# A change to a kernel

A Trainium2 kernel in raw Bass. Each change is traced through the code before it is run; then its result is given, and at the end why.

## The inputs

From the reference program:

~~~python
D_MODEL = 1024
BATCH = 1
SEQ = 512
DEPTH = 2
DEC_BATCH = 8
DEC_SEQ = 1
PAST_LEN = 1024
PAGE_SIZE = 128
HEAD_DIM = 64
ROT_DIM = HEAD_DIM // 4
ROPE_THETA = 500000.0
NSA_HEADS = 8
NSA_GROUPS = 2
NSA_HPG = NSA_HEADS // NSA_GROUPS
CMP_STRIDE = 16
CMP_BLOCK = 2 * CMP_STRIDE
SEL_BLOCK = 64
TOP_N = 16
WINDOW = 512
SB_HEADS = 4
FOX_HEADS = 4
FORGET_BIAS_INIT = 3.0
Q_BLOCK = 128
NSA_W = NSA_HEADS * HEAD_DIM
NSA_KV_W = NSA_GROUPS * HEAD_DIM
SB_W = SB_HEADS * HEAD_DIM
FOX_W = FOX_HEADS * HEAD_DIM
N_IN = NSA_W + 6 * NSA_KV_W + 3 * NSA_HEADS + 3 * SB_W + 3 * FOX_W + FOX_HEADS + 3 * D_MODEL
D_FF = ((8 * D_MODEL + 3 * 256 - 1) // (3 * 256)) * 256
SEL_FORCE_SCORE = 1.0e4
NEG_INF = -1.0e30
RMS_EPS = 1e-6
kernel_name = 'nsa_stickbreak_fox_hybrid_step'
~~~

The reference program's inputs, by name, type and shape:

~~~text
x_prompt: float32 [1, 512, 1024]
x_sample: float32 [8, 1, 1024]
cache_nsa_cmp_kv: float32 [2, 80, 128, 2, 2, 64]
cache_nsa_sel_kv: float32 [2, 80, 128, 2, 2, 64]
cache_sb_kv: float32 [2, 80, 128, 2, 4, 64]
cache_fox_kv: float32 [2, 80, 128, 2, 4, 64]
cache_fox_logf: float32 [2, 80, 128, 4]
state_nsa_win_kv: float32 [2, 8, 512, 2, 2, 64]
page_table: int32 [8, 8]
norm_mix_g: float32 [2, 1024]
norm_ffn_g: float32 [2, 1024]
norm_final_g: float32 [1024]
w_in: float32 [2, 1024, 5916]
b_forget: float32 [2, 4]
cmp_pos: float32 [2, 32, 64]
w_cmp_k: float32 [2, 2048, 64]
w_cmp_v: float32 [2, 2048, 64]
w_up_nsa: float32 [2, 512, 1024]
w_up_sb: float32 [2, 256, 1024]
w_up_fox: float32 [2, 256, 1024]
w_out: float32 [2, 1024, 1024]
w_ffn_gate: float32 [2, 1024, 2816]
w_ffn_up: float32 [2, 1024, 2816]
w_ffn_down: float32 [2, 2816, 1024]
~~~

## The kernel

This version passes the check below. Parts that the changes do not touch are left out, as marked.

~~~python
import concourse.bass as bass
from concourse import mybir
from contextlib import ExitStack
import numpy as np
P = 128
D = 1024
KD = D // P
SEQ, NS = 512, 8
T = SEQ + NS
H2 = T // 2
TT = SEQ // P
DEPTH = 2
PAST, PAGE = 1024, 128
NPG = PAST // PAGE
NPOOL = NS * NPG * 5 // 4
DH = 64
G = 2
STRIDE, CBLK = 16, 32
NCP = SEQ // STRIDE - 1
NCS = PAST // STRIDE - 1
NBLK = PAST // 64
WIN = 512
# ... lines 23 to 28 left out
CMPK, CMPV, SELK, SELV, WINK, WINV, SBQ, SBK, SBV, FXQ, FXK, FXV = 4, 5, 6, 7, 8, 9, 10, 12, 14, 16, 18, 20
NT = 22
QTILES = (0, 1, 2, 3, SBQ, SBQ + 1, FXQ, FXQ + 1)
ROPE = (0, 1, 2, 3, CMPK, SELK, WINK)
NAT = (CMPK, CMPV, SELK, SELV, WINK, WINV, SBK, SBK + 1, SBV, SBV + 1, FXK, FXK + 1, FXV, FXV + 1)
STORED = (("cmp", 0, 2), ("sel", 2, 2), ("win", 4, 2), ("sb", 6, 4), ("fox", 10, 4))
NATV = (SELV, WINV, SBV, SBV + 1, FXV, FXV + 1)
NATK = tuple(t for t in NAT if t not in NATV)
# ... lines 37 to 49 left out
RING = 3
NCH = len(CHUNKS)
assert NCH % RING == 0
UNITS = ([("cmp", b, h) for b in range(NS) for h in range(2)] + [("selk", b, 0) for b in range(NS)]
# ... lines 54 to 57 left out
USLOTS = 6
# ... lines 59 to 62 left out
PAIRS = [("nsa", t) for t in range(4)] + [("fox", 0), ("fox", 1)]
SOFT = [(p, br) for p in range(4) for br in ("cmp", "sel", "win")] + [(4, "fox"), (5, "fox")]
ITEMS = [(u, i) for u in range(len(SOFT)) for i in range(TT)]
TURNS = [(u, j) for u in UNITS[2 * NS:NKU] for j in range(KSTEPS[u[0]])]
# ... lines 67 to 72 left out
CMPT = 4 * NS
def in_order():
    dec = [("sc", 0), ("sc", 1), ("sc", 2)]
    last = {u[0]: n for n, (u, j) in enumerate(TURNS) if u[0][0] != "p"}
# ... lines 77 to 102 left out
    for a, b in ((parts[:cutoff], dec), (parts[cutoff:], val)):
        k = 0
        weight = [3 if p[0] in ("stick", "behind", "stick_v") else 1 for p in a]
        for n, p in enumerate(a):
# ... lines 107 to 112 left out
SCORE_OF = {n: k for k, n in enumerate(n for n, (u, j) in enumerate(TURNS) if u[0][0] != "p" and u[0] != "lf")}
class Layer:
    def __init__(self, more):
        self.more = more
def w_dmas(ch):
    return {"cmp": 2, "up": 4, "ffn": 2}.get(ch[0], {("in", 0): 8, ("in", 2): 2}.get(ch, 1))
def u_dmas(u):
    return {"cmp": 4, "selk": 8, "selv": 8, "wink": 1, "winv": 1}.get(u[0], 4)
def layer_counts():
    items = len(ITEMS)
    ksteps = CMPT + len(TURNS)
    c = dict(sq_ready=2 * KD, sq_used=2 * KD, rs_ready=2, h_ready=2 * KD, x_upd=2 * KD,
             proj_ps=NT, proj_ev=NT, rot_ps=len(ROPE), rope_done=len(ROPE), nat_ps=len(NAT), nat_ev=len(NAT),
# ... lines 126 to 132 stand in the diff
             smm=sum(KSTEPS[u[0]] for u in UNITS[:NKU] if u[0] in ("selk", "wink", "fxk", "sbk")),
             sc_ps=1, sc_nm=1, sc_exp=1, sc_p=1, pg_ps=1, drop=1, snew=3, s_ev=4, s_nm=3, s_exp=3, s_p=3,
             zt_ps=1, z_abs=1, z_sp=1, zc_ps=1, z_w=1, z_sum=1, dg=3,
             v_used=NU - NKU, acc_up=NS, so_ps=1, so_ev=1,
             mt_ps=56, mt_ev=48, mul=24, u_ready=8, ffn_g=NF, ffn_s=NF, ffn_u=NF, hid=NF, down_ps=8)
    return c
def build(nc, A, out):
    f32, bf16, i32 = mybir.dt.float32, mybir.dt.bfloat16, mybir.dt.int32
    ALU, ACT, AX = mybir.AluOpType, mybir.ActivationFunctionType, mybir.AxisListType
    PER = layer_counts()
    ctx = ExitStack()
    with ctx:
        def sb(name, shape, dt=f32):
            return ctx.enter_context(nc.sbuf_tensor(name, shape, dt))
        xT = sb("xT", [P, KD, T])
        hT = sb("hT", [P, KD, T])
        PT = sb("PT", [P, NT, T])
        ring = sb("ring", [P, RING, 4096])
# ... lines 151 to 169 left out
        bfb = sb("bfb", [P, DEPTH, 4])
        gam = sb("gam", [P, 2 * DEPTH + 1, KD])
        ncum = sb("ncum", [4, SEQ])
# ... lines 173 to 179 stand in the diff
        rr = sb("rr", [P, 2, 2])
        vnew = sb("vnew", [NS, len(NATV), P])
        pc = sb("pc", [64, 64])
        pgb = sb("pgb", [64, 72])
        s1 = sb("s1", [64, 32])
# ... lines 185 to 191 stand in the diff
            n = int(np.prod(shape))
            v = arena[:, at:at + n]
            if len(shape) == 1:
# ... lines 195 to 207 stand in the diff
        SS, PTs, SW, PTw = ar(0, 1025), ar(1028, NPG, 64), ar(1544, 513), ar(2060, 4, 64)
        SF, PTf = ar(2320, 1025), ar(3348, NPG, 32)
        za, zsp, zw = ar(3604, 256), ar(3860, 256), ar(4116, NPG, 32)
        acc = ar(0, 256)
        ZS = arena[64:96, 0:1024]
        LFP = ar(4880, 512)[0:NS * NPG]
        KT = ar(5396, 2, 512)
        sg = [vnat[:, :, :, :].rearrange("p a b c -> p (a b c)")[:, i * T:(i + 1) * T] for i in range(2)]
        dg = ar(4372, 3, 64)[0:64]
        DM, pcT, t17 = ar(4564, 160)[0:NS], ar(4724, 64)[0:64], ar(4788, 4, 20)[0:64]
        UP = ar(0, 12, T)
        fs = ar(0, 2, T)
        def C(name, rows=P):
            a, n = CONST[name]
            return cst[0:rows, a:a + n]
# ... lines 223 to 228 left out
        sems = {}
        for name in list(PER) + ["const_in", "const_ok", "xt_ps", "xt_in", "y_ps", "y_ev", "y_dma", "win_dma", "pg_in",
                                 "post_ps", "dve_chain", "act_chain", "init_z"] \
                + [f"w{i}" for i in range(RING)] + [f"u{i}" for i in range(USLOTS)]:
            sems[name] = ctx.enter_context(nc.semaphore(name))
        CREDIT = {"down_ps": PER["down_ps"], "v_used": PER["v_used"]}
        BASE = {"x_upd": KD}
        regs = {}
        def in_layers(eng, l):
# ... lines 238 to 240 left out
            return Layer(0)
        def count(eng, l, per, n):
            if not isinstance(l, Layer):
# ... lines 244 to 248 left out
        def at(eng, name, l, n):
            assert n >= 1, name
            return count(eng, l, PER[name], n + CREDIT.get(name, 0) + BASE.get(name, 0))
        def apart(eng):
            value = regs[eng.engine]["value"]
            eng.reg_add(value, value, 1)
            eng.reg_mul(value, value, 2)
# ... lines 256 to 262 stand in the diff
                             "down": lambda: ("down_ps", 2 * ch[1] + ch[2] + 1)}[k]()
        chunk_read[2] = ("gate_ps", 1)
        w_at, cnt = [], [0] * RING
        for n, ch in enumerate(CHUNKS):
            cnt[n % RING] += 16 * w_dmas(ch)
# ... lines 268 to 270 left out
        for n, u in enumerate(UNITS):
# ... lines 272 to 276 left out
        for n, u in enumerate(UNITS):
            if n < 2 * NS:
                unit_read.append(("kt_ps", 8 * (n // 4) + 4 + n % 4 + 1))
            elif n < NKU:
                unit_read.append(("kt_ps", CMPT + TURN_OF[u, KSTEPS[u[0]] - 1] + 1))
            else:
                unit_read.append(("v_used", n - NKU + 1))
        def weights_in(eng, l, ch):
            n = CHUNKS.index(ch)
            eng.wait_ge(sems[f"w{n % RING}"], count(eng, l, w_per[n % RING], w_at[n]))
            return ring[:, n % RING, :]
        def unit_in(eng, l, u):
            n = UNITS.index(u)
            eng.wait_ge(sems[f"u{n % USLOTS}"], count(eng, l, u_per[n % USLOTS], u_at[n]))
            return units[:, n % USLOTS, :]
# ... lines 292 to 297 left out
        def _(sp):
            dma = sp.dma_start
            dma(cst[:, :], A["consts"][:, 0:NKEEP]).then_inc(sems["const_in"], 16)
            dma(hT[:, :, :].rearrange("p a b -> p (a b)")[:, 0:NCONST - NKEEP], A["consts"][:, NKEEP:NCONST]).then_inc(sems["const_in"], 16)
            dma(ar(0, TT, D), A["x_prompt"][0].rearrange("(t p) d -> p t d", p=P)).then_inc(sems["const_in"], 16)
            dma(ar(TT * D, D)[0:NS], A["x_sample"].rearrange("b s d -> (b s) d")).then_inc(sems["const_in"], 16)
            with nc.allow_non_contiguous_dma(reason="norm gains and biases: a few kilobytes, once"):
                for i in range(DEPTH):
# ... lines 306 to 320 stand in the diff
                if n in (BEHIND, BEHIND + 1):
                    sp.wait_ge(sems["sb_pv"], at(sp, "sb_pv", Layer(0), 4))
                sp.wait_ge(sems[chunk_read[m][0]], at(sp, chunk_read[m][0], Layer(0 if n >= RING else -1), chunk_read[m][1]))
                slot, sem = ring[:, n % RING, :], sems[f"w{n % RING}"]
                w_in = A["w_in"][l].rearrange("(k p) n -> p k n", p=P)
                def put(at, k, cols, src):
                    dma(slot[:, at:at + k * cols].rearrange("p (k n) -> p k n", k=k), src).then_inc(sem, 16)
                if ch == ("in", 0):
                    for g in range(G):
                        for t in range(4):
                            dst = slot.rearrange("p (k t g d) -> p k t g d", k=KD, g=G, d=DH)[:, :, t, g, :]
                            dma(dst, w_in[:, :, g * 256 + t * DH:g * 256 + (t + 1) * DH]).then_inc(sem, 16)
                elif ch == ("in", 2):
                    v = slot.rearrange("p (k n) -> p k n", k=KD)
                    dma(v[:, :, 0:280], w_in[:, :, 1024:1304]).then_inc(sem, 16)
                    dma(v[:, :, 280:284], w_in[:, :, 2840:2844]).then_inc(sem, 16)
                elif ch[0] == "in":
# ... lines 338 to 344 stand in the diff
                elif ch[0] == "up":
                    cs = slice(ch[1] * 512, ch[1] * 512 + 512)
                    for g in range(G):
                        dst = slot[g * DH:(g + 1) * DH, 0:2048].rearrange("d (t n) -> d t n", t=4)
                        src = A["w_up_nsa"][l].rearrange("(g t d) n -> g d t n", g=G, t=4)[g][:, :, cs]
                        dma(dst, src).then_inc(sem, 16)
                    dst = slot[:, 2048:3072].rearrange("p (k n) -> p k n", k=2)
                    dma(dst, A["w_up_sb"][l].rearrange("(k p) n -> p k n", p=P)[:, :, cs]).then_inc(sem, 16)
                    dst = slot[:, 3072:4096].rearrange("p (k n) -> p k n", k=2)
                    dma(dst, A["w_up_fox"][l].rearrange("(k p) n -> p k n", p=P)[:, :, cs]).then_inc(sem, 16)
                elif ch[0] == "out":
                    put(0, KD, 512, A["w_out"][l].rearrange("(k p) n -> p k n", p=P)[:, :, ch[1] * 512:ch[1] * 512 + 512])
                elif ch[0] == "ffn":
                    for j, w in enumerate(("w_ffn_gate", "w_ffn_up")):
                        put(j * 2048, KD, 256, A[w][l].rearrange("(k p) n -> p k n", p=P)[:, :, ch[1] * 256:ch[1] * 256 + 256])
                else:
                    put(0, NF // 2, 256, A["w_ffn_down"][l].rearrange("(h k p) n -> h p k n", h=2, p=P)[ch[2]][:, :, ch[1] * 256:ch[1] * 256 + 256])
            page_regs = [sp.alloc_register(f"pages{i}") for i in range(NS * NPG // 2)]
            page_reg = sp.alloc_register("page")
            held = set()
            def load_unit(l, n):
                kind, b, h = UNITS[n]
                m = n - USLOTS
                src = unit_read[m] if m >= 0 else unit_read[last_in[n % USLOTS]]
                slot, sem = units[:, n % USLOTS, :], sems[f"u{n % USLOTS}"]
                def page(i):
                    (sp.reg_div if i % 2 else sp.reg_mod)(page_reg, page_regs[i // 2], NPOOL)
                    return sp.snap(page_reg, min_val=0, max_val=NPOOL - 1)
                def pages_known(first, n):
                    for k in range(first // 2, (first + n) // 2):
                        if k not in held:
                            held.add(k)
                            sp.reg_load(page_regs[k], pgt[0:1, 2 * k:2 * k + 1])
                            sp.reg_load(page_reg, pgt[0:1, 2 * k + 1:2 * k + 2])
                            sp.reg_mul(page_reg, page_reg, NPOOL)
                            sp.reg_add(page_regs[k], page_regs[k], page_reg)
                def rows(name):
                    a = A[name]
                    spec = "l n r t h d -> (l n) r (t h d)" if len(a.shape) == 6 else "l n r h -> (l n) (r h)"
                    return a.rearrange(spec)
                def free():
                    sp.wait_ge(sems[src[0]], at(sp, src[0], Layer(0 if m >= 0 else -1), src[1]))
                if kind == "fxk" and h == 1:
                    first = page(b * NPG)
                    if b == 0:
                        sp.wait_ge(sems["cvs_ps"], at(sp, "cvs_ps", Layer(0), 2))
                    for i in range(b * NPG, (b + 1) * NPG):
                        pg = page(i) if i > b * NPG else first
                        dma(LFP[i:i + 1, :], rows("cache_fox_logf")[bass.ds(l * NPOOL + pg, 1)]).then_inc(sems["lf_in"], 16)
                if kind in ("wink", "winv"):
                    c0 = 0 if kind == "wink" else P
                    free()
                    w = A["state_nsa_win_kv"].rearrange("l b (j p) t h d -> (l b) p j (t h d)", p=P)
                    dma(slot[:, 0:512].rearrange("p (j c) -> p j c", j=4), w[l * NS + b][:, :, c0:c0 + P]).then_inc(sem, 16)
                else:
                    name, c0, cols = {"cmp": ("cache_nsa_cmp_kv", 0, 256), "selk": ("cache_nsa_sel_kv", 0, 128),
                                      "selv": ("cache_nsa_sel_kv", 128, 128), "fxk": ("cache_fox_kv", 0, 256),
                                      "fxv": ("cache_fox_kv", 256, 256), "sbk": ("cache_sb_kv", 0, 256),
                                      "sbv": ("cache_sb_kv", 256, 256)}[kind]
                    k = 1024 // cols
                    pages_known(b * NPG + h * k, k)
                    first = page(b * NPG + h * k)
# ... lines 407 to 412 stand in the diff
                dma(out["s_win"].rearrange("l b r t h d -> (l b) r (t h d)")[bass.ds(l * NS, NS), 0:WIN - 1],
                    A["state_nsa_win_kv"].rearrange("l b r t h d -> (l b) r (t h d)")[bass.ds(l * NS, NS), 1:WIN]).then_inc(sems["win_dma"], 16)
                for n in range(RING + 3):
                    load_chunk(l, n)
                for n in range(USLOTS):
# ... lines 418 to 425 stand in the diff
                    load_chunk(l, n)
            sp.wait_ge(sems["win_dma"], 16 * DEPTH)
        @block.tensor
        def _(pe):
            mm = nc.tensor.matmul
            def tp(o, i, n):
# ... lines 432 to 438 stand in the diff
                for t in range(TT):
# ... lines 440 to 446 stand in the diff
                for k in range(KD):
                    pe.wait_ge(sems["sq_ready"], at(pe, "sq_ready", l, w * KD + k + 1))
                    mm(ps[:, 0, 0:H2], C("ones")[:, 0:P], sq[:, k % 2, 0:H2], start=k == 0, stop=k == KD - 1)
                    mm(ps[:, 1, 0:H2], C("ones")[:, 0:P], sq[:, k % 2, H2:T], start=k == 0, stop=k == KD - 1).then_inc(sems["sq_used"], 1)
            def tile(b, pairs, before=lambda k: None):
                n = len(pairs)
                for k, (w, a) in enumerate(pairs):
# ... lines 454 to 457 left out
            def project(l):
                def post(i):
                    pe.wait_ge(sems["proj_ev"], at(pe, "proj_ev", l, i + 1))
                    if i in ROPE:
# ... lines 462 to 466 left out
                        mm(ps[:, 4, 0:H2], rot, PT[:, i, 0:H2], start=True, stop=True)
                        mm(ps[:, 5, 0:H2], rot, PT[:, i, H2:T], start=True, stop=True).then_inc(sems["rot_ps"], 1)
# ... lines 469 to 479 left out
                for i in range(NT):
# ... lines 481 to 490 left out
                    last.then_inc(sems["proj_ps"], 1)
                    if i == WINV:
# ... lines 493 to 496 left out
                        for k in range(KD):
                            last = mm(ps[0:NS, 4, 264:292], hT[:, k, SEQ:T], w[:, k, 256:284], start=k == 0, stop=k == KD - 1)
# ... lines 499 to 503 left out
                post(NT - 1)
                nat(NT - 2)
                nat(NT - 1)
                for n, i in enumerate(NAT):
                    last = tp(ps[0:NS, n // 4, n % 4 * P:(n % 4 + 1) * P], PT[:, i, SEQ:T], P)
                last.then_inc(sems["new_ps"], 1)
            def cumulate(l):
# ... lines 511 to 513 left out
                for t in range(TT):
                    last = mm(ps[0:4, 4, t * P:SEQ], lfn[:, t, :], cum_fwd[:, 0:SEQ - t * P], start=t == 0, stop=True, skip_group_check=True)
                last.then_inc(sems["cum_ps"], 1)
            def compress(l):
                cumulate(l)
                def turned(q, kv):
# ... lines 520 to 548 stand in the diff
                    compressed(q, 0)
                    if q < 3:
                        turned(q + 1, 0)
                    compressed(q, 1)
                    if q < 3:
                        turned(q + 1, 1)
                    pe.wait_ge(sems["cs_ev"], at(pe, "cs_ev", l, 2 * q + 2))
                    if q == 0:
                        pe.wait_ge(sems["ck_ev"], at(pe, "ck_ev", l, 1))
                        tp(ps[0:NCP, 1, 0:P], ckP[:, 1, 0:NCP], P).then_inc(sems["cvt_ps"], 1)
                    if q == 2:
                        pe.wait_ge(sems["cvs_ev"], at(pe, "cvs_ev", l, 1))
                    apart(pe)
                    for i in range(2):
                        bb = 2 * (q % 2) + i
                        last = tp(ps[0:NCS, 0, bb * P:(bb + 1) * P], cvT[:, i, :], P)
                    if q % 2:
                        last.then_inc(sems["cvs_ps"], 1)
            def heads(idx):
                kind, t = PAIRS[idx]
                return t if kind == "nsa" else FXQ + t
            def scores(l, n):
# ... lines 571 to 575 left out
                for hh in range(2):
                    r = slice(hh * DH, (hh + 1) * DH)
# ... lines 578 to 668 left out
            def turn_s(l, n):
                u, j = TURNS[n]
                if u[0] == "lf":
                    pe.wait_ge(sems["lf_in"], at(pe, "lf_in", l, PER["lf_in"]))
# ... lines 673 to 679 left out
                pe.wait_ge(sems["kt_ev"], at(pe, "kt_ev", l, CMPT + n))
# ... lines 681 to 708 left out
                last.then_inc(sems["kt_ps"], 1)
            def score_s(l, n):
# ... lines 711 to 713 left out
                kind, b, h = u
                pe.wait_ge(sems["kt_ev"], at(pe, "kt_ev", l, CMPT + n + 1))
# ... lines 716 to 728 left out
            def news(l, c):
# ... lines 730 to 733 left out
                if c == 2:
                    pe.wait_ge(sems["kt_ev"], at(pe, "kt_ev", l, CMPT + TURN_OF[("lf",), 0] + 1))
# ... lines 736 to 763 left out
            def value_s(l, n):
                kind, b, h = UNITS[n]
                sk = dict(stop=True, skip_group_check=True)
                if n == NKU:
                    pe.wait_ge(sems["kt_ev"], at(pe, "kt_ev", l, CMPT + len(TURNS)))
# ... lines 769 to 785 left out
                else:
                    s = s.rearrange("p (j c) -> p j c", j=4)
                    p, rows = (PTf, slice(64, 96)) if kind == "fxv" else (zw, slice(96, 128))
# ... lines 789 to 791 left out
            def attend(l):
                pe.wait_ge(sems["cum_ev"], at(pe, "cum_ev", l, 1))
                pe.wait_ge(sems["cvt_ev"], at(pe, "cvt_ev", l, 1))
                pe.wait_ge(sems["cvs_ev"], at(pe, "cvs_ev", l, 2))
# ... lines 796 to 810 left out
            def merge(l):
# ... lines 812 to 830 left out
                for hf in range(2):
                    w = weights_in(pe, l, ("out", hf)).rearrange("p (k n) -> p k n", k=KD)
                    for c in range(4):
# ... lines 834 to 839 left out
                        tile(2 * (n % 4), [(w[:, k, c * P:(c + 1) * P], PT[:, UT[k], :]) for k in range(KD)]).then_inc(sems["mt_ps"], 1)
# ... lines 841 to 874 left out
            for k in range(KD):
                pe.wait_ge(sems["h_ready"], at(pe, "h_ready", DEPTH, k + 1))
# ... lines 877 to 880 left out
                tp(ps[0:NS, 5 + 2 * (k % 2), 0:P], hT[:, k, SEQ:T], P).then_inc(sems["y_ps"], 1)
        @block.scalar
        def _(act):
            fn = nc.scalar.activation
            act.wait_ge(sems["const_ok"], 1)
            act.wait_ge(sems["init_z"], 2)
            def norm(l, w):
                for k in range(KD):
                    act.wait_ge(sems["x_upd"], at(act, "x_upd", l, k + 1)) if w else act.wait_ge(sems["x_upd"], count(act, l, PER["x_upd"], k + 1))
                    if k >= 2:
                        act.wait_ge(sems["sq_used"], at(act, "sq_used", l, w * KD + k - 1))
                    fn(sq[:, k % 2, :], xT[:, k, :], ACT.Square).then_inc(sems["sq_ready"], 1)
                act.wait_ge(sems["sq_used"], at(act, "sq_used", l, (w + 1) * KD))
                fn(half(rs), pair(0), ACT.Sqrt, bias=epsb[:, 0:1], scale=1.0 / D).then_inc(sems["rs_ready"], 1)
            def project(l):
                rows = lambda a: a.rearrange("p (t c) -> p t c", t=TT)
# ... lines 897 to 899 left out
                def store(n):
# ... lines 901 to 904 left out
                    dst = out["p_" + name].rearrange("l a (t p) k h d -> (l a) p t (k h d)", p=P)[dl[0]][:, :, c0:c0 + P]
                    act.dma_start(dst, src).then_inc(sems["out_dma"], 16)
                def store_new(name, n, w):
                    if name == "win":
                        dst = out["s_win"].rearrange("l b r k h d -> l b r (k h d)")[dl[0]][:, WIN - 1, :]
                    else:
                        dst = out["s_" + name].rearrange("l b s k h d -> l (b s) (k h d)")[dl[0]]
                    act.dma_start(dst, natS[0:NS, n:n + w, :].rearrange("p a b -> p (a b)")).then_inc(sems["out_dma"], 16)
                def gates():
                    act.wait_ge(sems["gate_ev"], at(act, "gate_ev", l, 1))
                    fn(gnat[:, :, 0:24], gnat[:, :, 0:24], ACT.Sigmoid)
                    fn(gsmp[:, 0:24], gsmp[:, 0:24], ACT.Sigmoid).then_inc(sems["gate_sig"], 1)
                    fn(lft[:, :, :], lfn[:, :, :], ACT.Abs)
                    fn(lfst[:, :], lfs[:, :], ACT.Abs).then_inc(sems["lf_abs"], 1)
                    act.wait_ge(sems["lf_abs"], at(act, "lf_abs", l, 1))
                    link(fn(lft[:, :, :], lft[:, :, :], ACT.Exp, scale=-1.0))
                    link(fn(lfst[:, :], lfst[:, :], ACT.Exp, scale=-1.0))
                    fn(lft[:, :, :], lft[:, :, :], ACT.Ln, bias=1.0)
                    fn(lfst[:, :], lfst[:, :], ACT.Ln, bias=1.0).then_inc(sems["lf_ln"], 1)
                stored = 0
                for i in range(NT):
                    act.wait_ge(sems["proj_ps"], at(act, "proj_ps", l, i + 1))
                    fn(half(PT[:, i, :]), pair(2 * (i % 2)), ACT.Copy, scale=SCALE if i in QTILES else 1.0).then_inc(sems["proj_ev"], 1)
# ... lines 928 to 943 left out
                    act.dma_start(g64[:, :], gsmp[:, 0:24]).then_inc(sems["sig_dma"], 16)
                    act.dma_start(l32[:, :], lfs[:, :]).then_inc(sems["sig_dma"], 16)
                act.wait_ge(sems["sig_dma"], at(act, "sig_dma", l, 32))
# ... lines 947 to 954 stand in the diff
                ins.then_inc(sems["act_chain"], 1)
                act.wait_ge(sems["act_chain"], count(act, layer[0], ACT_CHAIN, acts[0]))
            def exponentials(l, n):
                u, i = ITEMS[n]
                w = NCP if SOFT[u][1] == "cmp" else (i + 1) * P
# ... lines 960 to 962 left out
                for hh in range(2):
                    last = fn(Pb[:, n % 2, hh, 0:w], ps[:, hh, 0:w], ACT.Exp, bias=nm[:, n % 2, hh:hh + 1], accum_out=sm[:, n % 2, hh:hh + 1])
                last.then_inc(sems["exp_done"], 1)
            def turn(l, n, hh):
# ... lines 967 to 972 left out
                if SOFT[u][1] == "cmp":
                    fn(PTb[0:NCP, 0, 0, i * P:(i + 1) * P], ps[0:NCP, 2, 0:P], ACT.Copy).then_inc(sems["pt_ev_a"], 1)
                else:
                    fn(PTb[:, 0, 0:i + 1, i * P:(i + 1) * P], ps[:, 2, 0:(i + 1) * P].rearrange("p (j c) -> p j c", c=P), ACT.Copy
                       ).then_inc(sems["pt_ev_a"], 1)
            def values(l, u):
                idx, br = SOFT[u]
                if br in ("win", "fox"):
                    act.wait_ge(sems["pv_done"], at(act, "pv_done", l, u + 1))
                    fn(PT[:, idx if idx < 4 else FXQ + idx - 4, 0:SEQ], ps[:, 3, :], ACT.Copy).then_inc(sems["o_ev"], 1)
            zp = ps[:, 0:3, :].rearrange("p b c -> p (b c)")[:, 0:1280]
            def stick(l, hd):
# ... lines 985 to 991 left out
                fn(zt, zt, ACT.Ln, bias=1.0).then_inc(sems["sb_ln"], 1)
            def behind(l, hd):
# ... lines 994 to 996 left out
                fn(wb, zp, ACT.Exp).then_inc(sems["sb_w"], 1)
            def stick_v(l, hd):
                if hd % 2:
                    act.wait_ge(sems["sb_pv"], at(act, "sb_pv", l, hd + 1))
                    fn(PT[:, SBQ + hd // 2, 0:SEQ], ps[:, 3, :], ACT.Copy).then_inc(sems["o_ev"], 1)
            def sc(l, part):
                if part == 0:
                    act.wait_ge(sems["sc_nm"], at(act, "sc_nm", l, 1))
                    fn(pc[:, 0:NCS], ps[0:64, 5, 64:64 + NCS], ACT.Exp, bias=s1[:, 0:1], accum_out=s1[:, 1:2]).then_inc(sems["sc_exp"], 1)
            def soft(l, i):
                S, rows = ((SS, 64), (SW, 64), (SF, 32))[i]
                act.wait_ge(sems["s_nm"], at(act, "s_nm", l, i + 1))
                fn(S[0:rows], S[0:rows], ACT.Exp, bias=s1[0:rows, 4 + 4 * i:5 + 4 * i], accum_out=s1[0:rows, 5 + 4 * i:6 + 4 * i]).then_inc(sems["s_exp"], 1)
            def zs(l, part):
                if part == 1:
# ... lines 1012 to 1014 left out
                    fn(za, za, ACT.Ln, bias=1.0).then_inc(sems["z_abs"], 1)
                elif part == 3:
                    act.wait_ge(sems["z_sum"], at(act, "z_sum", l, 1))
                    fn(zw[:, :, :].rearrange("p j c -> p (j c)"), za, ACT.Exp).then_inc(sems["z_w"], 1)
# ... lines 1019 to 1022 left out
            def merge(l):
                for n in range(48):
                    act.wait_ge(sems["mt_ps"], at(act, "mt_ps", l, n + 1))
                    hf, m = n // 24, n % 24
                    if m < 12:
                        if n >= 24:
                            act.wait_ge(sems["u_ready"], at(act, "u_ready", l, 4))
                        fn(half(UP[:, m, :]), pair(2 * (n % 4)), ACT.Copy).then_inc(sems["mt_ev"], 1)
                    else:
# ... lines 1032 to 1034 left out
                        fn(half(sg[k % 2]), pair(2 * (n % 4)), ACT.Sigmoid).then_inc(sems["mt_ev"], 1)
            def ffn(l):
                for i in range(NF):
                    act.wait_ge(sems["ffn_g"], at(act, "ffn_g", l, i + 1))
                    if i >= 2:
                        act.wait_ge(sems["hid"], at(act, "hid", l, i - 1))
                    fn(half(fs[:, i % 2, :]), pair(2 * (i % 2)), ACT.Silu).then_inc(sems["ffn_s"], 1)
            with act.Fori(0, DEPTH) as i:
                dl[0] = i
# ... lines 1044 to 1049 stand in the diff
                ffn(l)
            assert acts[0] == ACT_CHAIN, acts
            norm(DEPTH, 0)
            act.wait_ge(sems["y_ev"], KD)
            act.dma_start(out["y_prompt"][0].rearrange("(t p) d -> p t d", p=P), PT[:, 0:8, :].rearrange("p a b -> p (a b)")[:, 0:4096]
                          .rearrange("p (t d) -> p t d", t=TT)).then_inc(sems["y_dma"], 16)
            act.dma_start(out["y_sample"].rearrange("b s d -> (b s) d"), PT[0:NS, 8:10, :].rearrange("p a b -> p (a b)")[:, 0:D]).then_inc(sems["y_dma"], 16)
            act.wait_ge(sems["y_dma"], 32)
            act.wait_ge(sems["out_dma"], DEPTH * PER["out_dma"])
        @block.gpsimd
# ... lines 1060 to 1070 stand in the diff
                    w = NCP if br == "cmp" else (i + 1) * P
                    pool.wait_ge(sems["rr_ready"], at(pool, "rr_ready", l, n + 1))
                    apart(pool)
                    for hh in range(2):
# ... lines 1075 to 1077 left out
                        else:
                            c = (idx + 4 * hh) * 3 + ("cmp", "sel", "win").index(br)
# ... lines 1080 to 1082 left out
        def _(dve):
            v = nc.vector
            chain, layer = [0], [0]
            def link(ins):
                chain[0] += 1
                ins.then_inc(sems["dve_chain"], 1)
                dve.wait_ge(sems["dve_chain"], count(dve, layer[0], DVE_CHAIN, chain[0]))
# ... lines 1090 to 1096 stand in the diff
            last.then_inc(sems["const_ok"], 1)
            for b in (qn[:, :, :], qs[:, :, :, :], qf[:, :, :, :], pc[:, :], pgb[:, :]):
                last = v.memset(b, 0.0)
            last.then_inc(sems["init_z"], 1)
            dve.wait_ge(sems["init_z"], 1)
            for k in range(KD):
                dve.wait_ge(sems["xt_ps"], k + 1)
# ... lines 1104 to 1110 stand in the diff
                link(v.reciprocal(rinv, rs))
                if w:
                    dve.wait_ge(sems["mt_ps"], at(dve, "mt_ps", l, 48))
                for k in range(KD):
                    v.scalar_tensor_tensor(hT[:, k, :], xT[:, k, :], g(k), rinv, ALU.mult, ALU.mult).then_inc(sems["h_ready"], 1)
            def project(l):
                def rope(i):
# ... lines 1118 to 1121 left out
                    link(v.tensor_tensor(PT[:, i, :], PT[:, i, :], C("cos"), ALU.mult))
                    v.tensor_tensor(PT[:, i, :], PT[:, i, :], ropet, ALU.add).then_inc(sems["rope_done"], 1)
                def nat(i):
                    n = NAT.index(i)
                    dve.wait_ge(sems["nat_ps"], at(dve, "nat_ps", l, n + 1))
                    dst = vnat[:, NATV.index(i), :, :].rearrange("p t c -> p (t c)") if i in NATV else knat[:, NATK.index(i), :]
                    v.tensor_copy(dst, ps[:, 6 + n % 2, :]).then_inc(sems["nat_ev"], 1)
                for i in range(NT + 2):
# ... lines 1130 to 1136 left out
                    if i < NT and i in ROPE:
# ... lines 1138 to 1146 left out
                for i, t in enumerate(NATV):
# ... lines 1148 to 1152 left out
                for g in range(G):
                    r = slice(g * DH, (g + 1) * DH)
                    dst = qn[r, :, :].rearrange("p b c -> p (b c)")
                    for t in range(4):
                        v.tensor_copy(dst[:, g * 4 + t:g * 4 + t + 72 * 7 + 1:72], PT[r, t, SEQ:T])
                    for f in range(2):
                        c = 2 * f + g
                        v.tensor_copy(qs[r, f, :, :].rearrange("p b c -> p (b c)")[:, c:c + 36 * 7 + 1:36], PT[r, SBQ + f, SEQ:T])
                        last = v.tensor_copy(qf[r, f, :, :].rearrange("p b c -> p (b c)")[:, c:c + 36 * 7 + 1:36], PT[r, FXQ + f, SEQ:T])
                last.then_inc(sems["q_ev"], 1)
                dve.wait_ge(sems["cum_ps"], at(dve, "cum_ps", l, 1))
                v.tensor_scalar(ncum[:, :], ps[0:4, 4, :], -1.0, None, ALU.mult).then_inc(sems["cum_ev"], 1)
            def compress(l):
                dve.wait_ge(sems["new_ready"], at(dve, "new_ready", l, 1))
                def turned(q, kv):
# ... lines 1168 to 1176 stand in the diff
                        if kv:
                            last.then_inc(sems["ck_ev"], 1)
                    v.tensor_scalar(cvT[:, :, :] if kv else ckT[:, 2 * q:2 * q + 2, :],
                                    ps[:, 4 + kv, 0:W_OWN].rearrange("p (b n) -> p b n", b=2)[:, :, 0:NCS], cbias[:, kv:kv + 1], None, ALU.add
                                    ).then_inc(sems["cs_ev"], 1)
                turned(0, 0)
                turned(0, 1)
                for q in range(4):
                    compressed(q, 0)
                    if q < 3:
                        turned(q + 1, 0)
                    compressed(q, 1)
                    if q < 3:
                        turned(q + 1, 1)
                    if q == 0:
                        dve.wait_ge(sems["cvt_ps"], at(dve, "cvt_ps", l, 1))
                        v.tensor_copy(cvP[0:NCP, :], ps[0:NCP, 1, 0:P]).then_inc(sems["cvt_ev"], 1)
                    if q % 2:
                        dve.wait_ge(sems["cvs_ps"], at(dve, "cvs_ps", l, q // 2 + 1))
                        v.tensor_copy(cvS[:, 2 * q - 2:2 * q + 2, :].rearrange("p b n -> p (b n)"), ps[0:NCS, 0, :]).then_inc(sems["cvs_ev"], 1)
            def scores(l, n):
                u, i = ITEMS[n]
                w = NCP if SOFT[u][1] == "cmp" else (i + 1) * P
# ... lines 1200 to 1253 left out
            def turn_s(l, n):
                u, j = TURNS[n]
                dve.wait_ge(sems["kt_ps"], at(dve, "kt_ps", l, CMPT + n + 1))
                bank = ps[:, 4, :]
                if u[0] == "lf":
                    for hh in range(4):
                        last = v.tensor_copy(LF[:, :, :, hh], bank[:, hh * 64:(hh + 1) * 64].rearrange("p (b j) -> p j b", b=NS))
                    last.then_inc(sems["kt_ev"], 1)
                elif u[0] == "p_cmp":
                    v.tensor_copy(pcT[0:NCS, :], ps[0:NCS, 4, 0:64]).then_inc(sems["kt_ev"], 1)
                elif u[0] == "p_sel":
                    v.tensor_copy(PTs[:, :, :].rearrange("p j c -> p (j c)"), bank).then_inc(sems["kt_ev"], 1)
                elif u[0] == "p_win":
                    v.tensor_copy(PTw[:, :, :].rearrange("p j c -> p (j c)"), bank[:, 0:256]).then_inc(sems["kt_ev"], 1)
                elif u[0] == "p_fox":
                    v.tensor_copy(PTf[:, :, :].rearrange("p j c -> p (j c)"), bank[:, 0:256]).then_inc(sems["kt_ev"], 1)
                elif u[0] == "p_new":
                    v.tensor_copy(DM[:, :], ps[0:NS, 4, 0:160]).then_inc(sems["kt_ev"], 1)
                else:
# ... lines 1273 to 1275 left out
                    v.tensor_copy(KT[:, m % 2, :], bank).then_inc(sems["kt_ev"], 1)
            SOFTS = ((SS, 64, 1024), (SW, 64, 512), (SF, 32, 1024))
            def soft(l, i):
                S, rows, n = SOFTS[i]
# ... lines 1280 to 1290 left out
                v.tensor_reduce(s1[0:rows, c:c + 1], S[0:rows], AX.X, ALU.max, negate=True).then_inc(sems["s_nm"], 1)
            def weigh_s(l, i):
                S, rows, n = SOFTS[i]
# ... lines 1294 to 1299 left out
                v.tensor_scalar(dg[0:rows, i, 0:rows], ident[0:rows, 0:rows], S[0:rows, n:n + 1], None, ALU.mult).then_inc(sems["dg"], 1)
# ... lines 1301 to 1310 left out
            def value_s(l, n):
                kind, b, h = UNITS[n]
# ... lines 1313 to 1354 left out
            def ffn(l):
                for i in range(NF):
                    dve.wait_ge(sems["ffn_s"], at(dve, "ffn_s", l, i + 1))
                    dve.wait_ge(sems["ffn_u"], at(dve, "ffn_u", l, i + 1))
                    v.tensor_tensor(half(PT[:, i, :]), half(fs[:, i % 2, :]), pair(4 + 2 * (i % 2)), ALU.mult).then_inc(sems["hid"], 1)
# ... lines 1360 to 1385 left out
def constants():
    t = np.zeros((P, NCONST), np.float32)
    def put(name, a):
        c, n = CONST[name]
        t[0:a.shape[0], c:c + n] = a.reshape(a.shape[0], n)
# ... lines 1391 to 1418 left out
    put("blk", np.tile(np.arange(1, NBLK - 1), (64, 1)).astype(np.float32))
# ... lines 1420 to 1446 left out
~~~

## The check

Each version is built for the chip and then run in the instruction-level simulator with its race detector on. The run must end, and the outputs must be finite and agree with the reference within bounds. A version can fail by a data race, a semaphore race, a deadlock, NaN or inf, wrong values, a read of memory that it has not written, or a refusal by the build. The simulator fills memory that was never written with NaN and refuses most reads of bytes that still belong to an earlier tile.

## Change 1, to the kernel above

~~~diff
--- before.py
+++ after.py
@@ -126,7 +126,7 @@
              new_ps=1, new_ev=1, gate_ps=1, gate_ev=1, gate_sig=1, lf_abs=1, lf_ln=1, lf_done=1, cum_ps=1, cum_ev=1,
              sig_dma=32, lf_in=16 * NS * NPG, out_dma=16 * (len(NAT) + len(STORED) + 2), q_ev=1, new_ready=1,
              kc_own=2, ck_ev=1, cvt_ps=1, cvt_ev=1,
-             kt_ps=ksteps, kt_ev=ksteps, cs_ps=8, cs_ev=8, cvs_ps=2, cvs_ev=2, wv_in=32, cmp_zero=2,
+             kt_ps=ksteps, kt_ev=ksteps, kt_ea=CMPT, cs_ps=16, cs_ev=8, cvs_ps=2, cvs_ev=2,
              s_ps=items, nm_ready=items, exp_done=items, rr_ready=items, p_scaled=items, pt_ps=2 * items,
              pt_ev_a=items, pt_ev_d=items, pv_done=len(SOFT), o_ev=8,
              sbz_ps=4, sb_ln=4, sb_sp=4, sbc_ps=4, sb_w=4, sb_pv=4,
@@ -173,7 +173,7 @@
         ckP = sb("ckP", [P, 2, 32])
         cvP = sb("cvP", [32, P])
         cbias = sb("cbias", [P, 2])
-        posT = sb("posT", [P, DEPTH, CBLK])
+        posT = sb("posT", [P, DEPTH, STRIDE])
         LF = sb("LF", [P, NPG, NS, 4])
         nm = sb("nm", [P, 2, 2])
         sm = sb("sm", [P, 2, 2])
@@ -185,7 +185,7 @@
         pgt = sb("pgt", [1, NS * NPG], i32)
         epsb = sb("epsb", [P, 1])
         gl = sb("gl", [P, 2, KD])
-        posL = sb("posL", [P, CBLK])
+        posL = sb("posL", [P, STRIDE])
         bfl = sb("bfl", [P, 4])
         ps = ctx.enter_context(nc.psum_tensor("ps", [P, 8, 512], f32))
         def ar(at, *shape):
@@ -195,13 +195,13 @@
                 return v
             names = "abcd"[:len(shape)]
             return v.rearrange(f"p ({' '.join(names)}) -> p {' '.join(names)}", **dict(zip(names, shape)))
-        posn = ar(5120, DEPTH, G, DH)[0:CBLK]
+        posn = ar(5120, DEPTH, P)[0:STRIDE]
         sq, rs, rinv = ar(0, 2, T), ar(2 * T, T), ar(3 * T, T)
         ropet, knat, natS = ar(0, T), ar(T, len(NATV) + 2, TT * P), ar(T + 7 * 512 + 512, len(NAT), P)
-        KC = ar(0, 2, 2 * PAST + SEQ + CBLK)
+        KC = ar(0, 2, G, PAST + SEQ // 2 + STRIDE)
         W_OWN, W_POS = 2 * PAST // STRIDE, (2 * PAST + SEQ) // STRIDE
         cvT = ar(5184, 2, NCS)
-        WC = [ring[:, 2 * j, :].rearrange("p (l e) -> p l e", l=CBLK) for j in range(2)]
+        WC = [ring[:, 0, 1024 * j:1024 * (j + 1)].rearrange("p (m e) -> p m e", m=STRIDE) for j in range(2)]
         PTb = ring[:, 0, :].rearrange("p (a b c) -> p a b c", a=2, b=TT)
         Pb = ring[:, 2, 0:2048].rearrange("p (a b c) -> p a b c", a=2, b=2)
         zt, spb, wb = (ring[:, 0, i * 1280:(i + 1) * 1280] for i in range(3))
@@ -256,7 +256,7 @@
         chunk_read, up, mg, ou = {}, 0, 0, 0
         for n, ch in enumerate(CHUNKS):
             k = ch[0]
-            chunk_read[n] = {"in": lambda: ("proj_ps", (4, 8, None, 14, 18, 22)[ch[1]]), "cmp": lambda: ("cs_ps", 7),
+            chunk_read[n] = {"in": lambda: ("proj_ps", (4, 8, None, 14, 18, 22)[ch[1]]), "cmp": lambda: ("cs_ps", 16),
                              "up": lambda: ("mt_ps", 24 * ch[1] + 12),
                              "mg": lambda: ("mt_ps", 24 * ch[1] + 12 + 4 * (ch[2] + 1)),
                              "out": lambda: ("mt_ps", 48 + 4 * (ch[1] + 1)), "ffn": lambda: ("ffn_u", 2 * (ch[1] + 1)),
@@ -306,15 +306,10 @@
                     dma(gam[:, 2 * i, :], A["norm_mix_g"][i].rearrange("(k p) -> p k", p=P)).then_inc(sems["const_in"], 16)
                     dma(gam[:, 2 * i + 1, :], A["norm_ffn_g"][i].rearrange("(k p) -> p k", p=P)).then_inc(sems["const_in"], 16)
                 dma(gam[:, 2 * DEPTH, :], A["norm_final_g"].rearrange("(k p) -> p k", p=P)).then_inc(sems["const_in"], 16)
-            for g in range(G):
-                dma(posn[:, :, g, :], A["cmp_pos"].rearrange("l c d -> c l d")).then_inc(sems["const_in"], 16)
+            dma(posn[:, :, :], A["cmp_pos"].rearrange("l (m a) d -> m l (a d)", a=2)).then_inc(sems["const_in"], 16)
             dma(bfb[:, :, :], A["b_forget"].rearrange("l h -> (l h)").partition_broadcast(P)).then_inc(sems["const_in"], 16)
             dma(pgt[:, :], A["page_table"].rearrange("(a b) n -> a (b n)", a=1)).then_inc(sems["pg_in"], 16)
             sp.wait_ge(sems["pg_in"], 16)
-            def compression(l, name, slot, sem):
-                for g in range(G):
-                    dst = slot.rearrange("p (l e) -> p l e", e=P)[g * DH:(g + 1) * DH, :, g * DH:(g + 1) * DH]
-                    dma(dst, A[name][l].rearrange("(l d) e -> d l e", d=DH)).then_inc(sem, 16)
             def load_chunk(l, n):
                 ch = CHUNKS[n]
                 m = (n - RING) % NCH
@@ -338,7 +333,8 @@
                     c0 = (0, 512, 1024, 1304, 1816, 2328)[ch[1]]
                     put(0, KD, 512, w_in[:, :, c0:c0 + 512])
                 elif ch[0] == "cmp":
-                    compression(l, "w_cmp_k", slot, sem)
+                    for j, w in enumerate(("w_cmp_k", "w_cmp_v")):
+                        put(1024 * j, STRIDE, DH, A[w][l].rearrange("(m p) e -> p m e", p=P))
                 elif ch[0] == "mg":
                     c0 = 2844 + ch[2] * D + ch[1] * 512
                     put(0, KD, 512, w_in[:, :, c0:c0 + 512])
@@ -407,6 +403,10 @@
                     free()
                     for j in range(k):
                         pg = page(b * NPG + h * k + j) if j else first
+                        if kind == "cmp":
+                            dma(slot[j % 2 * DH:(j % 2 + 1) * DH, j // 2 * 512:(j // 2 + 1) * 512],
+                                rows(name)[l * NPOOL + pg].rearrange("(r a) c -> r (a c)", a=2)).then_inc(sem, 16)
+                            continue
                         dma(slot[:, j * cols:(j + 1) * cols], rows(name)[l * NPOOL + pg][:, c0:c0 + cols]).then_inc(sem, 16)
             with sp.Fori(0, DEPTH) as l:
                 in_layers(sp, l)
@@ -418,8 +418,6 @@
                     load_unit(l, n)
                 for n in range(RING + 3, BEHIND):
                     load_chunk(l, n)
-                sp.wait_ge(sems["proj_ps"], at(sp, "proj_ps", Layer(0), NT))
-                compression(l, "w_cmp_v", ring[:, 2, :], sems["wv_in"])
                 for n in range(USLOTS, NU):
                     load_unit(l, n)
                 for n in range(BEHIND, NCH):
@@ -432,7 +430,7 @@
                 return nc.tensor.transpose(o, i, ident[0:n, 0:n])
             pe.sem_inc(sems["down_ps"], PER["down_ps"])
             pe.sem_inc(sems["v_used"], PER["v_used"])
-            pe.wait_ge(sems["const_in"], 16 * 12)
+            pe.wait_ge(sems["const_in"], 16 * 11)
             for k in range(KD):
                 if k >= 2:
                     pe.wait_ge(sems["x_upd"], k - 1)
@@ -440,7 +438,7 @@
                     tp(ps[:, 2 * (k % 2), t * P:(t + 1) * P], ar(0, TT, D)[:, t, k * P:(k + 1) * P], P)
                 tp(ps[:, 2 * (k % 2) + 1, 0:NS], ar(TT * D, D)[0:NS, k * P:(k + 1) * P], NS).then_inc(sems["xt_ps"], 1)
             for i in range(DEPTH):
-                last = tp(ps[:, 4, i * CBLK:(i + 1) * CBLK], posn[:, i, :, :].rearrange("c g d -> c (g d)"), CBLK)
+                last = tp(ps[:, 4, i * STRIDE:(i + 1) * STRIDE], posn[:, i, :], STRIDE)
             last.then_inc(sems["post_ps"], 1)
             def norm(l, w):
                 pe.wait_ge(sems["x_upd"], count(pe, l, PER["x_upd"], w * KD + KD - 2))
@@ -520,29 +518,31 @@
                     for u in range(4):
                         b, h = 2 * q + u // 2, u % 2
                         step = 8 * q + 4 * kv + u
-                        s = unit_in(pe, l, ("cmp", b, h)).rearrange("p (j c) -> p j c", j=4)
+                        s = unit_in(pe, l, ("cmp", b, h)).rearrange("p (j a c) -> p j a c", j=2, a=2)
                         if step >= 2:
                             pe.wait_ge(sems["kt_ev"], at(pe, "kt_ev", l, step - 1))
-                        for j in range(4):
-                            last = tp(ps[:, 6 + step % 2, j * P:(j + 1) * P], s[:, j, kv * P:(kv + 1) * P], P)
+                            pe.wait_ge(sems["kt_ea"], at(pe, "kt_ea", l, step - 1))
+                        for a in range(2):
+                            for j in range(2):
+                                last = tp(ps[:, 6 + step % 2, (2 * a + j) * P:(2 * a + j + 1) * P], s[:, j, a, kv * P:(kv + 1) * P], P)
                         last.then_inc(sems["kt_ps"], 1)
                 def compressed(q, kv):
                     pe.wait_ge(sems["kt_ev"], at(pe, "kt_ev", l, 8 * q + 4 * kv + 4))
+                    pe.wait_ge(sems["kt_ea"], at(pe, "kt_ea", l, 8 * q + 4 * kv + 4))
                     if q:
                         pe.wait_ge(sems["cs_ev"], at(pe, "cs_ev", l, 2 * q + kv - 1))
                     else:
-                        if kv:
-                            pe.wait_ge(sems["wv_in"], at(pe, "wv_in", l, PER["wv_in"]))
-                        else:
+                        if kv == 0:
                             weights_in(pe, l, ("cmp", 0))
                             pe.wait_ge(sems["cum_ev"], at(pe, "cum_ev", l, 1))
-                        pe.wait_ge(sems["cmp_zero"], at(pe, "cmp_zero", l, kv + 1))
                         pe.wait_ge(sems["kc_own"], at(pe, "kc_own", l, kv + 1))
                     n = W_POS + 1 if q == 0 else W_OWN - 1
-                    for c in range(CBLK):
-                        last = mm(ps[:, 4 + kv, 0:n], WC[kv][:, c, :], KC[:, kv, c:c + STRIDE * (n - 1) + 1:STRIDE],
-                                  start=c == 0, stop=c == CBLK - 1)
-                    last.then_inc(sems["cs_ps"], 1)
+                    for m in range(STRIDE):
+                        for g in range(G):
+                            last = mm(ps[g * DH:(g + 1) * DH, 4 + kv, 0:n], WC[kv][:, m, :], KC[:, kv, g, m:m + 8 * (n - 1) + 1:8],
+                                      start=m == 0, stop=m == STRIDE - 1)
+                            if m == STRIDE - 1:
+                                last.then_inc(sems["cs_ps"], 1)
                 turned(0, 0)
                 turned(0, 1)
                 for q in range(4):
@@ -947,8 +947,23 @@
                 act.wait_ge(sems["out_dma"], at(act, "out_dma", l, PER["out_dma"]))
                 act.sem_inc(sems["new_ready"], 1)
                 for kv in range(2):
-                    fn(KC[:, kv, 2 * PAST:2 * PAST + SEQ], PT[:, CMPK + kv, 0:SEQ], ACT.Copy)
-                    fn(KC[:, kv, 2 * PAST + SEQ:2 * PAST + SEQ + CBLK], posL[:, :], ACT.Copy).then_inc(sems["kc_own"], 1)
+                    for g in range(G):
+                        for a in range(2):
+                            fn(KC[a * DH:(a + 1) * DH, kv, g, PAST:PAST + SEQ // 2], PT[g * DH:(g + 1) * DH, CMPK + kv, a:SEQ:2], ACT.Copy)
+                        last = fn(KC[:, kv, g, PAST + SEQ // 2:], posL[:, :], ACT.Copy)
+                    last.then_inc(sems["kc_own"], 1)
+            def compress(l):
+                def turned(q, kv):
+                    for u in range(4):
+                        step = 8 * q + 4 * kv + u
+                        act.wait_ge(sems["kt_ps"], at(act, "kt_ps", l, step + 1))
+                        for a in range(2):
+                            last = fn(KC[a * DH:(a + 1) * DH, kv, 1, u * 256:(u + 1) * 256],
+                                      ps[DH:P, 6 + step % 2, a * 256:(a + 1) * 256], ACT.Copy)
+                        last.then_inc(sems["kt_ea"], 1)
+                for q in range(4):
+                    for kv in range(2):
+                        turned(q, kv)
             acts, layer, dl = [0], [0], [0]
             def link(ins):
                 acts[0] += 1
@@ -1044,6 +1059,7 @@
                 l = layer[0] = in_layers(act, i)
                 norm(l, 0)
                 project(l)
+                compress(l)
                 attend(l)
                 merge(l)
                 norm(l, 1)
@@ -1060,11 +1076,6 @@
         def _(pool):
             with pool.Fori(0, DEPTH) as i0:
                 l = in_layers(pool, i0)
-                for j, c in enumerate((3, 5)):
-                    pool.wait_ge(sems[chunk_read[c][0]], at(pool, chunk_read[c][0], l, chunk_read[c][1]))
-                    apart(pool)
-                    nc.gpsimd.memset(WC[j][0:DH, :, DH:P], 0.0)
-                    nc.gpsimd.memset(WC[j][DH:P, :, 0:DH], 0.0).then_inc(sems["cmp_zero"], 1)
                 for n, (u, i) in enumerate(ITEMS):
                     idx, br = SOFT[u]
                     b = n % 2
@@ -1090,7 +1101,7 @@
             def own(ins, name, l, n):
                 ins.then_inc(sems[name], 1)
                 dve.wait_ge(sems[name], at(dve, name, l, n))
-            dve.wait_ge(sems["const_in"], 16 * 12)
+            dve.wait_ge(sems["const_in"], 16 * 11)
             v.memset(epsb[:, :], EPS)
             v.tensor_copy(identb, ident)
             last = v.tensor_copy(maskb[:, P:4 * P], hT[:, :, :].rearrange("p a b -> p (a b)")[:, 0:3 * P])
@@ -1104,7 +1115,7 @@
                 v.tensor_copy(xT[:, k, 0:SEQ], ps[:, 2 * (k % 2), :])
                 v.tensor_copy(xT[:, k, SEQ:T], ps[:, 2 * (k % 2) + 1, 0:NS]).then_inc(sems["x_upd"], 1)
             dve.wait_ge(sems["post_ps"], 1)
-            v.tensor_copy(posT[:, :, :], ps[:, 4, 0:DEPTH * CBLK].rearrange("p (l c) -> p l c", l=DEPTH)).then_inc(sems["init_z"], 1)
+            v.tensor_copy(posT[:, :, :], ps[:, 4, 0:DEPTH * STRIDE].rearrange("p (l c) -> p l c", l=DEPTH)).then_inc(sems["init_z"], 1)
             dve.wait_ge(sems["init_z"], 2)
             def norm(l, w, g):
                 dve.wait_ge(sems["rs_ready"], at(dve, "rs_ready", l, w + 1))
@@ -1168,9 +1179,12 @@
                     for u in range(4):
                         step = 8 * q + 4 * kv + u
                         dve.wait_ge(sems["kt_ps"], at(dve, "kt_ps", l, step + 1))
-                        v.tensor_copy(KC[:, kv, u * 512:(u + 1) * 512], ps[:, 6 + step % 2, :]).then_inc(sems["kt_ev"], 1)
+                        for a in range(2):
+                            last = v.tensor_copy(KC[a * DH:(a + 1) * DH, kv, 0, u * 256:(u + 1) * 256],
+                                                 ps[0:DH, 6 + step % 2, a * 256:(a + 1) * 256])
+                        last.then_inc(sems["kt_ev"], 1)
                 def compressed(q, kv):
-                    dve.wait_ge(sems["cs_ps"], at(dve, "cs_ps", l, 2 * q + kv + 1))
+                    dve.wait_ge(sems["cs_ps"], at(dve, "cs_ps", l, 2 * (2 * q + kv + 1)))
                     if q == 0:
                         link(v.tensor_copy(cbias[:, kv:kv + 1], ps[:, 4 + kv, W_POS:W_POS + 1]))
                         last = v.tensor_scalar(ckP[:, kv, 0:NCP], ps[:, 4 + kv, W_OWN:W_OWN + NCP], cbias[:, kv:kv + 1], None, ALU.add)
~~~

### Trace

**Step 1. The diff in order.**
- Counts: `kt_ea=CMPT` (32) is new, `cs_ps` goes from 8 to 16, and `wv_in` and `cmp_zero` go.
- `posT`, `posL` and `posn` go from 32 position columns to 16. `KC` becomes `(2, G, 1296)`. Both `WC` views move into ring slot 0.
- `chunk_read` for "cmp" becomes `("cs_ps", 16)`.
- SP: one `posn` DMA, two `put` calls for the weights, the "cmp" page DMA paired by token, and the `w_cmp_v` load removed with its `proj_ps` wait.
- PE: `const_in` 11, position transposes of 16 rows, a new transpose order in banks 6/7, and two column halves into bank `4 + kv`.
- ACT: own-token copies split by g and a, and a new `compress` that evacuates partitions 64..127.
- Pool: the memsets go. DVE: evacuates partitions 0..63 and waits for doubled `cs_ps` values.

**Step 2. Constants.** The `const_in` DMAs are two for constants, two for x, 2*2+1 = 5 gains, one `posn` and one `bfb`, so 11. Both printed waits say `16 * 11`. `posn` ends at 5120+256 = 5376, and the x_sample rows end at 5120, so there is no overlap. Source `"l (m a) d -> m l (a d)"` puts positions 2m and 2m+1 side by side. The transpose gives partition a*64+d, column m, in `ps[:, 4, i*16:...]`, and the DVE copy takes 2*16 columns. The lines that fill `posL` from `posT` are left out; both shrank alike.

**Step 3. Weights.** `"(m p) e -> p m e"` with p=128 has row m*128+p = (2m+a)*64+d, so p = a*64+d. That matches `posL`. The slot holds K at 0..1023 and V at 1024..2047, and `WC[j]` reads `1024 * j`. `w_dmas` gives 2 for "cmp", and two puts are issued. Is slot 0 the right one? The old `WC[0]` was `ring[:, 0]`, filled by this same chunk. `weights_in` at q=0, kv=0 waits for both DMAs; kv=1 follows on the same queue. The slot is reloaded only after `cs_ps` 16, the last matmul of q=3, kv=1.

**Step 4. Who else writes slot 0 while `WC[1]` is live?** `PTb` and `zt` lie there. `turn` on ACT writes `PTb` in attend, whose source is transposes that PE issues after compress. The Trainium skill (TensorE page) says matmuls complete in program order, so the last `WC` read is over by then. `Pb` is in slot 2, which no longer holds weights; ACT passed `proj_ps` 22 before using it.

**Step 5. Page loads.** `k = 4` pages per unit and four DMAs, matching `u_dmas`. Page j goes to partitions (j%2)*64+r, columns (j//2)*512 + a*256 + c. For j=3 that is partitions 64..127, columns 512..1023: the end is in bounds. The view `"p (j a c)"` with j=2, a=2 has c=256. Transposing `s[:, j, a, kv*128:...]` gives column j*128+p = page*64+r, the pair index. PSUM half a therefore holds 256 pairs of parity a, and the rows are (g, d).

**Step 6. KC indexing.** Unit u fills columns u*256..u*256+255, so 0..1023 for four units. Own tokens fill 1024..1279 and positions 1280..1295. For q=0, n = 161: m + 8*160 reaches 1295 at m=15, the last column. `W_OWN` = 128 begins at 8*128 = 1024, and own block 30 (index 158) ends at 1279. Index 160 reads only positions, which is the bias. For q>0, n = 127 reaches 1023; the second sequence's block 62 is index 126. Sums over m and a cover the same 32 tokens. Slices `a:SEQ:2` give 256 elements for both a.

**Step 7. PSUM groups.** For m=0, g=0 starts on partitions 0..63 and g=1 starts on 64..127 of the same bank. Does the second start clear the first group's bits? The Trainium skill (PSUM page) limits the clear to the bank times the 32-partition quadrants written: 0,1 against 2,3. No loss. M is 64 and the starts are 0 and 64, legal column tiles. Both open groups share a bank without `skip_group_check`; how the group check treats disjoint partitions is not shown, and this stays a small doubt.

**Step 8. `cs_ps`.** Each compressed(q, kv) increments twice. DVE waits for 2*(2q+kv+1): 2 first, 8 at q=1, kv=1, and 16 last. PE's reuse of bank 4+kv waits for `cs_ev` 2q+kv-1: for q=1, kv=0 that is 1, the evacuation of (0,0). This closes.

**Step 9. Banks 6/7 with two readers.** DVE reads partitions 0..63 and ACT 64..127 of one bank, possibly at once. Those are separate quadrants, and the PSUM page measures such pairs as clean. PE at step s waits for both `kt_ev` and `kt_ea` at s-1: step 2 needs 1, step 17 needs 16, step 31 needs 30. `compressed(3, 1)` waits for 32 of both, so later users of the banks follow ACT as well. Inputs and outputs at partitions 0 and 64 with 64 rows are ordinary accesses; PSUM is only read, and neither engine is Pool.

**Step 10. ACT overwriting KC under the matmuls.** DVE's `turned(1, 0)` comes after its `cs_ps` wait, but ACT waits only for `kt_ps` 9 at step 8. Can it overtake? PE issues `compressed(0, 0)` before the step 8 transposes, and in-order completion means `kt_ps` 9 implies those matmuls finished reading. For kv=1, step 12 follows `compressed(0, 1)` likewise; at q=3, step 28 follows `compressed(2, 1)`. The order holds.

**Step 11. ACT's new arena ranges.** Own writes now touch 1024..1295, 2320..2591, 3616..3887 and 4912..5183; compress adds 1296..2319 and 3888..4911. Earlier holders are `knat` (520..4615) and `natS` (4616 on), drained by output DMAs; ACT waits for `out_dma` first. `rs` and `rinv` were overwritten by `knat` before that. DVE reads of `natS` in left-out lines cannot be ruled on, yet the old own copy already wrote 4640..5183 at this point. `ropet` (0..519) meets only DVE writes. `kc_own` rises once per kv, after both g.

**Step 12. After compress.** `LFP` (4880 on) is loaded after `cvs_ps` 2, which PE signals after `compressed(3, 1)` and its `kt_ea` wait. DVE's arena writes come after its `cs_ps` 16.

**Step 13. Removed waits and deadlock.** SP lost `proj_ps` NT, but units from 6 on wait in `free()` for `kt_ps`, and chunks keep their own waits. Pool lost its early waits; its first access now waits for `rr_ready`. ACT's compress waits for `kt_ps` only; PE's transposes need units and the previous evacuations, and DVE needs `new_ready`, given before compress. No cycle appears. No printed use of `wv_in` or `cmp_zero` remains.

**Step 14. Weighing.** No fault was found. The riskiest new access is ACT's write of `KC[..., 1, ...]` for q+1, closed by the wait for `kt_ps` at `step + 1` together with PE's order. Leftover doubt lies in the interleaved groups of one bank and in the left-out `posL` lines. The forecast is a pass.

Verdict before the run: it passes the check (chance of passing: 83 in 100).

### Result

The version passed the check. It also gave the right result on a Trainium2 chip.

## Why change 1 passed

A near version failed with a data race:

~~~text
PsumBankConflict: PSUM bank conflict (core 0): Activation READ(ps) and the earlier DVE READ(ps) both use PSUM bank 6, partitions 0-31, and nothing orders them: the earlier instruction is DVE instruction #106 and engine Activation is only synchronized with DVE instructions through #88.
Prior Instruction I-16235 : DVE TensorCopy wait:S[kt_ps]>=R[DVE_wait_value] out=[dt.float32@arena_set:[[6500, 64], [1, 256]]] in=[dt.float32@ps_set+3072:[[4096, 64], [1, 256]]] 
Current Instruction I-14009 : ACT Activation wait:S[kt_ps]>=R[Activation_wait_value] out=[dt.float32@arena_set+416000:[[6500, 64], [1, 256]]] in=[dt.float32@ps_set+3328:[[4096, 64], [1, 256]], 0, 1, 0] func=ActivationFunctionType.Copy 
~~~

From that version to this one:

~~~diff
--- before.py
+++ after.py
@@ -958,8 +958,7 @@
                         step = 8 * q + 4 * kv + u
                         act.wait_ge(sems["kt_ps"], at(act, "kt_ps", l, step + 1))
-                        for g in range(G):
-                            a = 1 - g
-                            last = fn(KC[a * DH:(a + 1) * DH, kv, g, u * 256:(u + 1) * 256],
-                                      ps[g * DH:(g + 1) * DH, 6 + step % 2, a * 256:(a + 1) * 256], ACT.Copy)
+                        for a in range(2):
+                            last = fn(KC[a * DH:(a + 1) * DH, kv, 1, u * 256:(u + 1) * 256],
+                                      ps[DH:P, 6 + step % 2, a * 256:(a + 1) * 256], ACT.Copy)
                         last.then_inc(sems["kt_ea"], 1)
                 for q in range(4):
@@ -1181,7 +1180,7 @@
                         step = 8 * q + 4 * kv + u
                         dve.wait_ge(sems["kt_ps"], at(dve, "kt_ps", l, step + 1))
-                        for g in range(G):
-                            last = v.tensor_copy(KC[g * DH:(g + 1) * DH, kv, g, u * 256:(u + 1) * 256],
-                                                 ps[g * DH:(g + 1) * DH, 6 + step % 2, g * 256:(g + 1) * 256])
+                        for a in range(2):
+                            last = v.tensor_copy(KC[a * DH:(a + 1) * DH, kv, 0, u * 256:(u + 1) * 256],
+                                                 ps[0:DH, 6 + step % 2, a * 256:(a + 1) * 256])
                         last.then_inc(sems["kt_ev"], 1)
                 def compressed(q, kv):
~~~

The easiest break is the evacuation of bank `6 + step % 2`. DVE and ACT both start on `kt_ps` at `step + 1`, and nothing orders one against the other. What keeps it right is the split by partition. DVE reads `ps[0:DH, 6 + step % 2, ...]`, quadrants 0 and 1, and ACT reads `ps[DH:P, 6 + step % 2, ...]`, quadrants 2 and 3.

The near version split the same bank by g and column half. For g=0 DVE read `ps[0:64]`, columns 0..255 (`ps_set+3072`), while ACT with a=1 read the same 64 partitions, columns 256..511 (`ps_set+3328`). The message names that pair: bank 6, partitions 0-31, `DVE instruction #106`. Disjoint columns did not help.

The deciding rule is the PSUM page's, and the message agrees: two engines may not use one bank and 32-partition quadrant at once, reads against reads included. The page reports different quadrants of one bank as clean.

PE writes the bank again only after `kt_ev` and `kt_ea` both reach `step - 1`. ACT's overwrite of `KC` is held behind the matmuls by `kt_ps` and PE's in-order completion.

The trace in hindsight. The forecast was right, and step 9 decided it: separate quadrants for the two readers, with both counts gating PE. Step 10 closed the other risk, ACT overwriting `KC`.

Step 13 is false in "units from 6 on wait in `free()` for `kt_ps`": units whose slot was last read by a value step wait for `v_used`, by `unit_read.append(("v_used", n - NKU + 1))`. Step 1 is loose in two places that change nothing later: `WC[0]` was already in ring slot 0, so only `WC[1]` changes slot, and `posn` goes from 32 to 16 rows, not columns. The other numbers recount correctly, among them 11 DMAs, n = 161 and 127, column 1295, and the `KC` ranges in step 11.

The result settles step 7's doubt over interleaved groups in one bank. The `posL` fill and the DVE reads of `natS` rested on left-out lines; the run showed no fault there.

To carry over. When one PSUM bank's evacuation is split between VectorE and ScalarE with no order between them, check that at every trip their partition ranges fall in different 32-partition quadrants; disjoint columns are not enough, even for two reads. Check also that the next TensorE write waits for both.
